# A change to a kernel

A Trainium2 kernel in Tile. Each change is traced through the code before it is run; then its result is given, and at the end why.

## The inputs

From the reference program:

~~~python
D_MODEL = 1024
BATCH = 1
SEQ = 1024
DEPTH = 1
GLA_HEADS = 4
GLA_KEY_DIM = D_MODEL // 2
GLA_VALUE_DIM = D_MODEL
GLA_HEAD_K = GLA_KEY_DIM // GLA_HEADS
GLA_HEAD_V = GLA_VALUE_DIM // GLA_HEADS
GATE_RANK = 16
GATE_NORMALIZER = 16.0
CHUNK = 64
POOL_GROUPS = 4
POOL_WIDTH = D_MODEL // 2
POOL_GROUP_W = POOL_WIDTH // POOL_GROUPS
POOL_OUT_GROUP_W = D_MODEL // POOL_GROUPS
POOL_WINDOWS = (2, 4, 8, 16)
N_BRANCHES = 2
D_FF = -(-8 * D_MODEL // (3 * 256)) * 256
IN_WIDTH = 2 * GLA_KEY_DIM + 2 * GLA_VALUE_DIM + 2 * GATE_RANK + POOL_WIDTH + N_BRANCHES * D_MODEL
EPS = 1e-6
kernel_name = "bidir_gla_pool_hybrid_block"
_drawn_inputs = setup_inputs
def setup_inputs(seed: int = 0) -> dict:
    key = jax.random.key(seed)
    ks = jax.random.split(key, 16)
    def nrm(k, shape, scale):
        return jax.random.normal(k, shape, jnp.float32) * scale
    return {
        'x': nrm(ks[0], (BATCH, SEQ, D_MODEL), 1.0),
        'norm_mix': 1.0 + nrm(ks[1], (DEPTH, D_MODEL), 0.05),
        'w_in': nrm(ks[2], (DEPTH, D_MODEL, IN_WIDTH), D_MODEL ** -0.5),
        'w_decay_up_fwd': nrm(ks[3], (DEPTH, GATE_RANK, GLA_KEY_DIM), GATE_RANK ** -0.5),
        'b_decay_fwd': nrm(ks[4], (DEPTH, GLA_KEY_DIM), 0.1),
        'w_decay_up_bwd': nrm(ks[5], (DEPTH, GATE_RANK, GLA_KEY_DIM), GATE_RANK ** -0.5),
        'b_decay_bwd': nrm(ks[6], (DEPTH, GLA_KEY_DIM), 0.1),
        'gla_norm': 1.0 + nrm(ks[7], (DEPTH, GLA_VALUE_DIM), 0.05),
        'w_branch_gla': nrm(ks[8], (DEPTH, GLA_VALUE_DIM, D_MODEL), GLA_VALUE_DIM ** -0.5),
        'w_pool_group': nrm(ks[9], (DEPTH, POOL_GROUPS, POOL_GROUP_W, POOL_OUT_GROUP_W), POOL_GROUP_W ** -0.5),
        'pool_scale': 1.0 + nrm(ks[10], (DEPTH, D_MODEL), 0.05),
        'w_out': nrm(ks[11], (DEPTH, D_MODEL, D_MODEL), D_MODEL ** -0.5),
        'norm_ffn': 1.0 + nrm(ks[12], (DEPTH, D_MODEL), 0.05),
        'w_ffn_in': nrm(ks[13], (DEPTH, D_MODEL, 2 * D_FF), D_MODEL ** -0.5),
        'w_ffn_out': nrm(ks[14], (DEPTH, D_FF, D_MODEL), D_FF ** -0.5),
        'norm_final': 1.0 + nrm(ks[15], (D_MODEL,), 0.05),
    }
def setup_inputs(seed=0):
    import zlib
    import numpy as np
    out = dict(_drawn_inputs(seed))
    spreads = {}
    factors = {'b_decay_fwd': 5.826,
     'b_decay_bwd': 5.618,
     'gla_norm': 3.698,
     'pool_scale': 3.761,
     'norm_ffn': 3.266}
    for name, (base, spread) in spreads.items():
        noise = np.random.default_rng([zlib.crc32(name.encode()), seed]).standard_normal(out[name].shape)
        drawn = base * np.exp(spread * noise) if base else spread * noise
        out[name] = __import__('jax').numpy.asarray(drawn.astype(out[name].dtype))
    for name, factor in factors.items():
        out[name] = (out[name] * factor).astype(out[name].dtype)
    return out
~~~

## The kernel

This version passes the check below. Parts that the changes do not touch are left out, as marked.

~~~python
from contextlib import ExitStack
from functools import partial
from itertools import chain, cycle
import concourse.bass as bass
import concourse.tile as tile
from concourse import mybir
from concourse.masks import make_identity
from concourse._compat import with_exitstack
F32 = mybir.dt.float32
F32R = mybir.dt.float32r
BF16 = mybir.dt.bfloat16
U8 = mybir.dt.uint8
AF = mybir.ActivationFunctionType
ALU = mybir.AluOpType
P = 128
D = 1024
SEQ = 1024
KT = D // P
NT = SEQ // P
HALF = 512
HEADS = 4
# ... lines 22 to 26 left out
SUB = 64
GROUPS = 4
WINDOWS = (2, 4, 8, 16)
PAD = 8
D_FF = 2816
FT = D_FF // P
EPS = 1e-6
Q0, K0, V0, R0 = 0, 512, 1024, 2048
LR0 = 3072
U0 = LR0 + 2 * RANK
GA0 = U0 + 512
GB0 = GA0 + D
INV_NORMALIZER = 1.0 / 16.0
PAIRS = FT // 2
# ... lines 41 to 46 stand in the diff
@with_exitstack
def kernel_body(
    ctx: ExitStack,
    tc: tile.TileContext,
    x: bass.AP,
    norm_mix: bass.AP,
    w_in: bass.AP,
    w_decay_up_fwd: bass.AP,
    b_decay_fwd: bass.AP,
    w_decay_up_bwd: bass.AP,
# ... lines 57 to 67 left out
):
    nc = tc.nc
    x, out = x[0], out[0]
    w_in, w_branch, w_out = w_in[0], w_branch_gla[0], w_out[0]
# ... lines 72 to 75 left out
    tmp = ctx.enter_context(tc.tile_pool(name="tmp", bufs=6))
    small = ctx.enter_context(tc.tile_pool(name="small", bufs=5))
    ps_mm = ctx.enter_context(tc.tile_pool(name="ps_mm", bufs=MM_BANKS, space=bass.MemoryType.PSUM))
    ps_g = ctx.enter_context(tc.tile_pool(name="ps_g", bufs=8 - MM_BANKS, space=bass.MemoryType.PSUM))
# ... lines 80 to 85 left out
    def slot(dtype=F32, shape=(2, HALF), s="slot"):
        return slots.tile([P, *shape], dtype, tag="slot", name=name(s))
# ... lines 88 to 93 left out
    def bank(pool, s="ps"):
        return pool.tile([P, HALF], F32, tag=pool.name, name=name(s))
# ... lines 96 to 112 left out
    for g, w in enumerate(WINDOWS):
# ... lines 114 to 119 left out
    side, aside = [], []
    pending, credit = [], [0.0]
    put_off = []
    def soon(delay, *steps):
        put_off.extend([delay, step] for step in steps)
    def settle():
        while put_off:
            put_off.pop(0)[1]()
    def pump(dt):
        for entry in put_off:
            entry[0] -= dt
        while put_off and put_off[0][0] <= 0:
            put_off.pop(0)[1]()
        if pending:
            credit[0] += dt
            if credit[0] >= 2:
                credit[0] = 0.0
                pending.pop(0)()
        if aside:
            aside[0][1] -= dt
            if aside[0][1] <= 0 and not pending:
                cost = next(aside[0][0], None)
                if cost is None:
                    aside.pop(0)
                else:
                    aside[0][1] += cost
# ... lines 146 to 148 left out
        while side and side[0][1] <= 0:
            try:
                side[0][1] += next(side[0][0])
            except StopIteration:
                side.pop(0)
    def begin(gen, delay=0.0):
        side.append([gen, delay])
    def finish_side():
        while side:
            for _ in side[0][0]:
                pass
            side.pop(0)
    def split_to(hi, lo, src, eng=nc.vector):
        nc.scalar.copy(hi, src)
        eng.tensor_tensor(lo, src, as_f32(hi), op=ALU.subtract)
    def load(src, kts, c0, width):
        per = min(HALF // width, kts)
        tiles = []
        for k0 in range(0, kts, per):
            raw = wts.tile([P, per, width], F32, tag="raw", name=name("raw"), bufs=4)
            nc.sync.dma_start(
                raw[:, :, :],
                src[k0 * P : (k0 + per) * P, c0 : c0 + width].rearrange("(k p) c -> p k c", p=P),
            )
            tiles.append(raw)
        return tiles
    class Weights:
        def __init__(self, tiles):
            self.per = tiles[0].shape[1]
            self.parts = []
            self.todo = [partial(self.split, raw) for raw in tiles]
            pending.extend(self.todo)
# ... lines 181 to 185 left out
        def finish(self):
            while len(self.parts) < len(self.todo):
                pending.pop(0)()
        def __call__(self, k):
            return tuple(t[:, k % self.per, :] for t in self.parts[k // self.per])
    class FirstWeights(Weights):
        def __init__(self, tiles, low):
            self.per, self.low = 2, low
            self.todo = tiles
            self.parts = [tuple(slot(F32R, (2, VL), s) for s in ("fwh", "fwl")) for _ in tiles]
# ... lines 196 to 198 left out
            return (partial(nc.vector.tensor_copy, hi, src),
                    partial(nc.gpsimd.tensor_tensor, lo, src, as_f32(hi), op=ALU.subtract))
        def split_low(self):
            for i, (hi, _) in enumerate(self.parts):
                nc.scalar.copy(hi[:, :, DV:], self.low[:, 2 * i : 2 * i + 2, :])
            for i, (hi, lo) in enumerate(self.parts):
                nc.gpsimd.tensor_tensor(
                    lo[:, :, DV:], self.low[:, 2 * i : 2 * i + 2, :], as_f32(hi[:, :, DV:]), op=ALU.subtract
                )
    order = []
# ... lines 209 to 215 stand in the diff
        src = next(order, None)
        if src is not None:
            loaded.append(load(*src))
    def prepare():
        if not loaded:
            fetch()
        if loaded:
            ready.append(Weights(loaded.pop(0)))
            credit[0] = -2.0
    def take(ahead=True):
        if not ready:
            prepare()
        w = ready.pop(0)
# ... lines 229 to 233 left out
    def products(ps, a, b, first=True, last=True, onto=False):
        for n, (i, j) in enumerate(((0, 0), (0, 1), (1, 0))):
            nc.tensor.matmul(ps, a[i], b[j], start=first and n == 0, stop=last and n == 2, skip_group_check=onto)
    def mm3(ps, a, b, first, last, onto=False):
        products(ps, a, b, first, last, onto)
        pump(ps.shape[-1] / HALF)
    class Activations:
        def __init__(self, s):
            self.s, self.tiles = s, {}
# ... lines 243 to 250 left out
    def feature_major(w, act, half, kts=KT):
        ps = bank(next(mm_banks))
# ... lines 253 to 255 left out
    def rms_scale(ms, width, s):
        rs = vec(width, s)
        nc.vector.tensor_scalar(rs[:, :], ms, EPS, None, op0=ALU.add)
# ... lines 259 to 271 left out
    def gain_and_split(ps, kp, t0, act, gain):
        c = slice((t0 % 4) * P, (t0 % 4 + 2) * P)
        both = range(2 * kp, 2 * kp + 2)
        srcs = [(ps[:, i * 2 * P : (i + 1) * 2 * P], gain[:, k : k + 1]) for i, k in enumerate(both)]
        for k, (src, g) in zip(both, srcs):
            nc.scalar.activation(act(k, t0 // 4)[0][:, c], src, AF.Copy, scale=g)
        for k, (src, g) in zip(both, srcs):
# ... lines 279 to 282 left out
    def to_features(xn, t0, act, gain, every):
        for kp in range(KT // 2):
            ps = bank(ps_g, "tr")
# ... lines 286 to 293 left out
    rows = [tmp.tile([n, P], F32, tag="t2", name="rows", padded_shape=[P, HALF + 2 * PAD]) for n in (8, n_rows)]
    uraw = slot(F32, (HEADS, 2, DK), "uraw")
    lraw = slot(F32, (KT, 2 * RANK), "lraw")
# ... lines 297 to 300 left out
    def load_up(i, d, w):
        r = 2 * RANK * i + RANK * d
        nc.sync.dma_start(uraw[r : r + RANK, :, d, :], w[0].rearrange("r (h c) -> r h c", h=HEADS))
    load_x(0)
    load_rows(rows[0], 0, norm_mix, 8)
    nc.sync.dma_start(lraw[:, :, :], w_in[:, LR0:U0].rearrange("(k p) c -> p k c", p=P))
    load_x(1)
    first_raw = load(*next(order))
    for t in (2, 3):
        load_x(t)
    for i, (v, n) in enumerate(vec_rows):
        load_rows(rows[1], sum(n for _, n in vec_rows[:i]), v, n)
# ... lines 313 to 322 left out
    def values(w, v, t):
        ps = bank(ps_mm)
        for kt in range(KT):
            mm3(ps[:, :DV], tokens(hT(kt, t // 4), t), w(kt), kt == 0, kt == KT - 1)
        split_to(*(part[:, t % 4, :] for part in v[t // 4]), ps[:, :DV])
    low_rows = slot(F32, (NT, 4, 2 * RANK), "lr")
    lrT = slot(F32R, (2, HALF), "lrT")
    up = slot(F32R, (HEADS, 2, DK), "up")
    low_banks = {}
    def put_values(v, t, ps):
        rs = raw_scales.get(t)
        hi, lo = (part[:, t % 4, :] for part in v[t // 4])
        low = ps[:, DV:VL].unsqueeze(1).broadcast_to([P, 4, 2 * RANK])
        if rs is None:
            nc.scalar.copy(hi, ps[:, :DV])
            nc.scalar.copy(low_rows[:, t, :, :], low)
# ... lines 339 to 345 left out
    def first_values(w, v, t):
        ps = bank(ps_mm)
        for kt in range(KT):
            mm3(ps[:, :VL], tokens(hT(kt, t // 4), t), w(kt), kt == 0, kt == KT - 1)
        put_values(v, t, ps)
    def transpose_low(t):
        half, i = t // 4, t % 4
        if i == 0:
            low_banks[half] = bank(ps_g, "lt")
        ps = low_banks[half]
        nc.tensor.transpose(ps[:, i * P : (i + 1) * P], low_rows[:, t, :, :].rearrange("p a r -> p (a r)"), ident[:, :])
        if i == 3:
            nc.scalar.copy(lrT[:, half, :], ps[:, :])
            nc.vector.tensor_tensor(lrT[64:96, half, :], ps[64:96, :], as_f32(lrT[64:96, half, :]), op=ALU.subtract)
    def up_weights():
        nc.scalar.copy(up[:, :, :, :], uraw[:, :, :, :])
# ... lines 362 to 365 left out
        for _ in range(n):
            nc.tensor.transpose(spun[:, :P], ident[:, :], ident[:, :])
    spun = bank(ps_mm, "spun")
# ... lines 369 to 374 left out
    vps = bank(ps_g, "vps")
    def vectors(i, at):
        n = cols[i].shape[1]
        nc.tensor.transpose(vps[:, at : at + n], rows[i][:, :], ident[:n, :n])
# ... lines 379 to 382 left out
    trs = [bank(ps_g, "tr") for _ in range(KT // 2)]
    def raw_transposes(t):
        for kp, ps in enumerate(trs):
# ... lines 386 to 392 left out
        ps = trs[k // 2]
        return ps[:, (k % 2) * 2 * P : (k % 2 + 1) * 2 * P], g_mix[:, k : k + 1], hT(k, 0)
    def raw_high(k):
        src, g, (hi, _) = raw_part(k)
        nc.scalar.activation(hi[:, : 2 * P], src, AF.Copy, scale=g)
    def raw_low(k):
        src, g, (hi, lo) = raw_part(k)
# ... lines 400 to 402 left out
    highs, lows = zip(*(w.split_values(i) for i in range(KT // 2)))
    for kp in range(KT // 2):
        for k in (2 * kp, 2 * kp + 1):
            raw_high(k)
        for i, k in enumerate((2 * kp, 2 * kp + 1)):
# ... lines 408 to 415 left out
    first_two = [bank(ps_mm) for _ in range(2)]
    terms = [(0, 0, 0)]
    for k in range(1, KT):
        terms += [(k, 0, 0), (k - 1, 1, 0)]
    terms += [(KT - 1, 1, 0)]
    terms += [None] + [(k, 0, 1) for i in (3, 0, 1, 2) for k in (2 * i, 2 * i + 1)]
    for n, term in enumerate(terms):
# ... lines 423 to 428 left out
        for t, ps in enumerate(first_two):
# ... lines 430 to 432 left out
    for kp, ps in enumerate(trs):
# ... lines 434 to 441 left out
    for d, w_up in enumerate((w_decay_up_fwd, w_decay_up_bwd)):
# ... lines 443 to 447 left out
    def spread_scales():
        scales_of.append(bank(ps_g, "sc"))
# ... lines 450 to 453 left out
    def mending(kp):
        hi, lo = (t[:, :, :] for t in hT.pair(kp, 0))
        def join():
            wholes[kp] = slot(s="hs")
            nc.vector.tensor_tensor(wholes[kp][:, :, :], as_f32(hi), as_f32(lo), op=ALU.add)
# ... lines 459 to 463 left out
        def cast():
            nc.scalar.copy(hi, wholes[kp][:, :, :])
# ... lines 466 to 468 left out
    for t in range(2, NT):
# ... lines 470 to 476 left out
        if t == 6:
            for _ in range(2):
                pending.pop(0)()
            steps = [(1, spread_scales)]
            for kp in range(KT // 2):
                steps += [(0.5 + 5 * kp + d, f) for d, f in zip((0, 1.8, 3.6, 5.2), mending(kp))]
            for delay, step in sorted(steps, key=lambda x: x[0]):
                soon(delay, step)
# ... lines 485 to 496 left out
    def flush(eng=nc.sync):
        while deferred:
            eng.dma_start(*deferred.pop(0))
    UP = (1, 6, 7, 4)
    FIRST = (1, 2, 5)
    add = partial(nc.vector.tensor_tensor, op=ALU.add)
    sub = partial(nc.vector.tensor_tensor, op=ALU.subtract)
    psub = partial(nc.gpsimd.tensor_tensor, op=ALU.subtract)
    padd = partial(nc.gpsimd.tensor_tensor, op=ALU.add)
# ... lines 506 to 513 left out
    def loading(srcs, tiles, blank=2):
        def loads():
            for t, src in zip(tiles, srcs):
                nc.sync.dma_start(t, src)
        yield loads, None, None
        for _ in range(blank):
            yield None, None, None
    def rows_of(w, k, left=False):
# ... lines 522 to 524 left out
        srcs = [both[:, :, i, :] if left else both[:, i, :, :] for i in range(2)]
        return (x11, x12, x21, x22), loading(srcs, [t[:, :, :] for t in raw])
# ... lines 527 to 538 left out
    def unit_jobs(n):
        raw = [slot(F32, (KT, P), "fraw")[:, :, :] for _ in range(2)]
# ... lines 541 to 544 left out
        for op, p, src in (
            (None, 4, a22), (None, 1, a11), (None, 2, a12), (partial(padd, a22, a21, a22), 5, a22),
            (partial(psub, a21, a11, a21), 7, a21), (partial(psub, a11, a22, a11), 6, a11),
            (partial(psub, a12, a12, a11), 3, a12),
        ):
            yield op, src, u_out[n][p]
    right = {}
    held = {}
    h_out = {(kp, j): dram.tile([P, 2, HALF], F32, name=f"h_out{kp}{j}") for kp in range(KT // 2) for j in range(2)}
    def whole_jobs():
        for (kp, j), dst in h_out.items():
            hi, lo = (as_f32(t[:, :, :]) for t in hT.pair(kp, j))
            yield partial(add, slot(s="hs")[:, :, :], hi, lo), None, dst[:, :, :]
    def wholes_of(c, *blocks):
        tiles = [slot(s="hs")[:, :, :] for _ in blocks]
        return tiles, loading([h_out[2 * i + c, j][:, :, :] for i, j in blocks], tiles, BLANK)
    def feature_jobs(c):
        def diff(dst, a, b, p=None):
            return partial(sub, dst, a, b), p and dst, p
        (b12, b11, b22), loads = wholes_of(c, (0, 1), (0, 0), (1, 1))
        yield from loads
        yield diff(b11, b12, b11)
        yield diff(b12, b22, b12)
        yield diff(b22, b22, b11, 6)
        yield None, b11, 5
        yield None, b12, 7
        held[c] = b22, diff
    def fourth_jobs(c):
        b22, diff = held.pop(c)
        (b21,), loads = wholes_of(c, (1, 0))
        yield from loads
        yield diff(b21, b21, b22, 4)
# ... lines 577 to 579 left out
        return slot(F32R, s="trl" if low else "trh")[:, :, :]
    def beside(jobs, every, put, lag, eng):
        casts, differ = [None] * lag, None
        puts = [[] for _ in range(put)]
        while True:
            job = next(jobs, None)
            if not any((job, *casts, differ, *puts)):
                return
            for pair in puts.pop(0):
                eng.dma_start(*pair)
            puts.append([])
            if differ:
                src, hi, dst = differ
                lo = part_for(src, True)
                nc.vector.tensor_tensor(lo, src, as_f32(hi), op=ALU.subtract)
                if len(src.shape) == 2:
                    puts[-1].append((dst[:, 1, :], as_f32(lo)))
                else:
                    right.setdefault(dst, []).append((hi, lo))
            differ, cast = None, casts.pop(0)
            if cast:
                src, dst = cast
                hi = part_for(src, False)
                nc.scalar.copy(hi, src)
                if len(src.shape) == 2:
                    eng.dma_start(dst[:, 0, :], as_f32(hi))
                differ = src, hi, dst
            casts.append(None)
            if job:
                op, src, dst = job
                if op:
                    op()
                if src is not None:
                    casts[-1] = src, dst
                elif dst is not None:
                    puts[-1].append((dst, op.args[0]))
            yield every
    def prepare_beside(jobs, every, put=PUT, lag=1, eng=nc.sync):
        aside.append([beside(chain(*jobs), every, put, lag, eng), every])
    def finish_beside():
        while aside:
# ... lines 621 to 627 stand in the diff
            if i not in ws:
                ws[i] = take(len(ready) < 2)
            ps = feature_major(ws[i], hT, half)
            nc.scalar.activation(dsts[i][:, half, :], ps[:, :], AF.Copy, scale=1.0 if i else DK**-0.5)
        return dsts
    def attention(h, q, k):
        qe = [slot(s="qe") for _ in range(2)]
        ke = [slot(s="ke") for _ in range(2)]
        fac = {}
        runs = ((1, 1), (0, 1), (0, 0), (1, 0))
        zs, las = {}, {}
        for half, d in runs:
            z = bank(ps_g, "z")
# ... lines 641 to 643 left out
            nc.vector.tensor_scalar(la[:, :], z[:, :], bias, 0.0, op0=ALU.add, op1=ALU.min)
            nc.scalar.activation(z[:, :], z[:, :], AF.Abs, bias=bias)
            zs[half, d] = z
            las[half, d] = la
            yield 1.3
        for run in runs:
            nc.scalar.activation(zs[run][:, :], zs[run][:, :], AF.Exp, scale=-1.0)
        if unscaled:
            unscaled.pop()()
        yield 3.5
        flush()
        for run in runs:
            nc.scalar.activation(zs[run][:, :], zs[run][:, :], AF.Ln, bias=1.0)
        yield 6.5
        totals = {}
        def sums(half, d):
            la, z = las[half, d], zs[half, d]
# ... lines 661 to 666 left out
            if d == 0:
                nc.vector.tensor_tensor_scan(cs[:, :], cy, la[:, :], 0.0, op0=ALU.mult, op1=ALU.add)
                nc.vector.tensor_copy(tot[:, :], cs3[:, :, SUB - 1])
            else:
                nc.vector.memset(cs[:, 0:1], 0.0)
                nc.vector.tensor_tensor_scan(
                    cs[:, 1:], la[:, : HALF - 1], cy[:, 1:], 0.0, op0=ALU.add, op1=ALU.mult
                )
                nc.vector.tensor_tensor(tot[:, :], cs3[:, :, SUB - 1], la3[:, :, SUB - 1], op=ALU.add)
            first = cs.rearrange("p (n a c) -> p n a c", a=2, c=SUB)[:, :, 0, :]
            tot2 = tot.rearrange("p (n a) -> p n a", a=2)
            nc.vector.tensor_tensor(first, first, tot2[:, :, 0:1].broadcast_to([P, 4, SUB]), op=ALU.subtract)
            totals[half, d] = tot
        def exponentials(half, d):
            cs, tot, e_q = zs[half, d], totals.pop((half, d)), qe[half]
# ... lines 682 to 687 left out
        def apply_decay(half, d):
            f, e_q, e_k = fac[half, d], qe[half], ke[half]
            f2 = f[:, :8].rearrange("p (n a) -> p n a", a=2)
            nc.vector.tensor_tensor(e_k[:, d, :], zs[half, d][:, :], k[:, half, :], op=ALU.mult)
# ... lines 692 to 702 left out
        def split_with(lows, hi, lo, src):
            nc.scalar.copy(hi, src)
# ... lines 705 to 709 left out
        def transposed_keys(half, d, lows=None):
            kp = bank(ps_g, "kp")
# ... lines 712 to 716 left out
        def advance(old, n, d, kt):
            kv = bank(ps_g, "kv")
# ... lines 719 to 723 left out
            else:
                nc.vector.scalar_tensor_tensor(
                    new, kv[:, :DV], after, old[:, :], op0=ALU.mult, op1=ALU.add
# ... lines 727 to 731 left out
        def scores(half, lows=None):
            sc = [bank(ps_g, "sc") for _ in range(2)]
# ... lines 734 to 764 left out
        while h not in v_heads:
            yield 0.5
        v = v_heads[h]
        def value(n):
            return tuple(part[:, n % 4, :] for part in v[n // 4])
# ... lines 770 to 772 left out
        for n in range(NT - 1, 0, -1):
# ... lines 774 to 778 left out
            while lows:
                lows.pop()()
# ... lines 781 to 797 left out
        for n in range(NT):
            half, i = n // 4, n % 4
            op = bank(ps_g, "op")
            products(op[:, :DV], tokens(p, n), value(n), last=False)
            terms = []
            if n < NT - 1:
                terms.append((chunk_of(qe, n, 1), sb[half][:, i, :]))
            if n > 0:
                terms.append((chunk_of(qe, n, 0), sf[:, :]))
            for j, (a, b) in enumerate(terms):
                if j == len(terms) - 1 and n < NT - 1:
                    state, old = advance(old, n, 0, kts[half, 0])
                    sf = s1((DV,), "sf")
# ... lines 811 to 816 stand in the diff
            if n == 0:
                yield 0.38
                kts[1, 0] = transposed_keys(1, 0)
            if n == 1:
                yield 0.75
                q_next = scores(1)
            if n == 3:
                p = q_next
            yield 1.02
        rs = rms_scale(ms[:, :], NT, "ors")
        if h == HEADS - 1:
            o_heads[h] = o
        def normalize():
# ... lines 830 to 832 left out
            if h < HEADS - 1:
                for half in range(2):
                    later(o_out[h][:, 4 * half : 4 * half + 4, :], o[half][:, :, :])
        unscaled.append(normalize)
        if h == HEADS - 1:
            unscaled.pop()()
    o_out = [dram.tile([P, NT, DV], F32, name=f"o_out{h}") for h in range(HEADS - 1)]
    def load_o(h):
        o_heads[h] = [slot(shape=(4, DV), s="ol") for _ in range(2)]
        for half in range(2):
            nc.sync.dma_start(o_heads[h][half][:, :, :], o_out[h][:, 4 * half : 4 * half + 4, :])
    for h in range(HEADS):
        qk = project_qk([(i, half) for i in range(2) for half in range(2)] if h else [(i, half) for half in (1, 0) for i in range(2)])
        begin(attention(h, *qk))
        if h == 0:
            prepare_beside(map(branch_jobs, range(4)), 6)
            prepare_beside([whole_jobs()], 4)
# ... lines 850 to 854 left out
        v_heads[h] = v
    class Unit:
        def __init__(self, w, cols):
            self.parts, self.srcs = {}, {}
            self.raw, self.w, self.cols = [], w, list(cols)
        def load(self):
            if self.cols:
                c0 = self.cols.pop(0)
                raw = slot(F32, (KT, P), "fraw")
                nc.sync.dma_start(raw[:, :, :], self.w[:, c0 : c0 + P].rearrange("(k p) c -> p k c", p=P))
                self.raw.append(raw)
        def block(self, i, j):
            return self.raw[i][:, 4 * j : 4 * j + 4, :]
        def combined(self, a, b, op):
            s = wts.tile([P, 4, P], F32, tag="raw", name=name("fs"), bufs=4)[:, :, :]
            nc.vector.tensor_tensor(s, a, b, op=op)
            return s
        def source(self, p):
            b = self.block
            if p in (1, 2, 4):
                return b(*{1: (0, 0), 2: (0, 1), 4: (1, 1)}[p])
            if p not in self.srcs:
                if p == 5:
                    args = b(1, 0), b(1, 1), ALU.add
                elif p == 6:
                    args = self.source(5), b(0, 0), ALU.subtract
                elif p == 7:
                    args = b(0, 0), b(1, 0), ALU.subtract
                else:
                    args = b(0, 1), self.source(6), ALU.subtract
                self.srcs[p] = self.combined(*args)
            return self.srcs[p]
        def step(self, p):
            src = self.source(p)
            hi = wts.tile([P, 4, P], F32R, tag="wh", name=name("wh"))[:, :, :]
            lo = wts.tile([P, 4, P], F32R, tag="wl", name=name("wl"))[:, :, :]
            split_to(hi, lo, src, nc.gpsimd)
            self.parts[p] = hi, lo
        def __call__(self, p, k):
            return tuple(t[:, k, :] for t in self.parts[p])
    def bank_of(z, p):
        if p == 1:
            z.u = bank(ps_mm)
        elif p == 5:
            z.x = bank(ps_g)
        return bank(ps_g) if p == 2 else z.u if p in UP else z.x
    class Ahead:
        def __init__(self, units, sequence):
            self.units, self.coming = units, list(sequence)
        def step(self):
            if not self.coming:
                return False
            n, p = self.coming.pop(0)
            self.units[n].step(p)
            if self.coming:
                n, p = self.coming[0]
                self.units[n].source(p)
            return True
    def run_of(n, first):
        return [(n, 1), (n, 5)] + [(n - 1, 4)] * (n > first) + [(n, p) for p in (6, 2, 3, 7)]
    def last_run(n):
        return run_of(n, 0)[:-3] + [(n, p) for p in (2, 7, 3, 4)]
    def steps_of(n, last=False):
        return [(n, p) for p in ((1, 5, 6, 2, 7, 3, 4) if last else (1, 5, 6, 2, 3, 4, 7))]
    def product(unit, p, ps, right):
        for k in range(4):
            mm3(
                ps[:, :], unit(p, k), tuple(t[:, k % 2, :] for t in right[p][k // 2]),
                k == 0 and p in FIRST, k == 3, p not in FIRST,
            )
    ob_out = {(i, half): dram.tile([P, 4, HALF], F32, name=f"ob_out{i}{half}") for i in range(2) for half in range(2)}
    gate_units = [(U0 + 2 * i * P, U0 + (2 * i + 1) * P) for i in range(2)]
    gate_units += [(c0 + 2 * i * P, c0 + (2 * i + 1) * P) for c0 in (GA0, GB0) for i in range(KT // 2)]
# ... lines 928 to 945 stand in the diff
        sr = t2(s="sr")
        nc.scalar.activation(sr[:, :], src, AF.Silu)
        tp = bank(ps_g, "tp")
        for i in range(4):
            nc.tensor.transpose(
                tp[:, i * P : (i + 1) * P],
                o_heads[j // 2][half][:, i, (j % 2) * P : (j % 2 + 1) * P], ident[:, :],
            )
        if j // 2 not in oT:
            oT[j // 2] = [slot(s="o") for _ in range(2)], []
        tiles, there = oT[j // 2]
        nc.vector.scalar_tensor_tensor(
            tiles[half][:, j % 2, :], tp[:, :], g_gla[:, j : j + 1], sr[:, :], op0=ALU.mult, op1=ALU.mult
        )
        there.append((j, half))
        if len(there) == 4:
            c = j // 2 % 2
            for half, t in enumerate(tiles):
                later(ob_out[j // 4, half][:, 2 * c : 2 * c + 2, :], t[:, :, :])
# ... lines 965 to 1041 stand in the diff
    def pooled(g, u, hi, lo):
        width = WINDOWS[g]
        n = HALF + 2 * PAD
        for half in range(2):
            s = t2(n, s="ws")
            nc.vector.tensor_tensor(s[:, 1:n], u[half][:, : n - 1], u[half][:, 1:n], op=ALU.add)
            yield 1
            lo_p, hi_p, step = 1, n, 1
            while 2 * step < width:
                a = t2(n, s="ws")
                lo_p, hi_p = lo_p + step, hi_p - step
                nc.vector.tensor_tensor(
                    a[:, lo_p:hi_p], s[:, lo_p - step : hi_p - step], s[:, lo_p + step : hi_p + step], op=ALU.add
                )
                yield 1
                s, step = a, 2 * step
# ... lines 1058 to 1064 left out
            nc.scalar.copy(hi[:, half, :], s[:, body])
# ... lines 1066 to 1095 left out
    def data_split(src):
        hi, lo = (slot(F32R, s=s)[:, :, :] for s in ("dh", "dl"))
        src = src[:, :, :]
        nc.scalar.copy(hi, src)
        soon(2, partial(nc.vector.tensor_tensor, lo, src, as_f32(hi), op=ALU.subtract))
# ... lines 1101 to 1109 left out
    def branch_sum(p, c):
# ... lines 1111 to 1113 left out
        elif p == 6:
# ... lines 1115 to 1117 left out
        elif p == 4:
            sub(b21, b21, t2s[c][:, :, :])
    def branch_piece(p, c):
        def load():
            if p in WEIGHT_A:
                i, j = WEIGHT_A[p]
                return weight_load(chunk(w_branch, j, i, c))
            return weight_load(s_out[p][:, 2 * c : 2 * c + 2, :])
# ... lines 1126 to 1128 left out
        def make(raw):
            b = {1: ob[0, 0], 2: ob[1, 0], 3: ob[1, 1], 4: ob[1, 0], 5: ob[0, 0], 6: t2s, 7: ob[0, 1]}[p][c]
            right = data_split(b)
            return weight_split(raw), right
        return load, sums, make
# ... lines 1134 to 1138 left out
    def merged_piece(p, c):
        def load():
            if p in WEIGHT_B:
                i, j = WEIGHT_B[p]
                return weight_load(chunk(w_out, i, j, c))
            return weight_load(t_wo[p][:, 2 * c : 2 * c + 2, :])
        def sums():
            def block(i, j):
                return merged[i, j][c][:, :, :]
            if p == 6:
                s3s.append(slot(s="s3"))
                sub(s3s[c][:, :, :], block(0, 0), block(1, 0))
                add(block(1, 0), block(1, 0), block(1, 1))
                sub(block(0, 0), block(1, 0), block(0, 0))
            elif p == 3:
# ... lines 1154 to 1157 left out
        return load, sums, make
# ... lines 1159 to 1162 left out
    def load_pooled(g):
        while g not in stored:
            next(side[0][0])
        pools[g] = [slot(F32R, s=s) for s in ("ph", "pl")]
        for n, t in enumerate(pools[g]):
# ... lines 1168 to 1175 left out
    def pooling():
        for g in range(GROUPS):
# ... lines 1178 to 1189 left out
            stored.add(g)
# ... lines 1191 to 1193 left out
    def finish_late():
        while late:
            late.pop(0)()
    class Gates:
        def __init__(self, n):
            self.unit = gunits[n]
            self.kind, self.at = ("u", n) if n < 2 else ("a", n - 2) if n < 6 else ("b", n - 6)
            self.rows, self.done = [], []
        def row(self, i):
            while len(self.rows) <= i:
                self.rows.append(slot(s="ga"))
            return self.rows[i]
        def run(self, p):
            ps = bank_of(self, p)
            product(self.unit, p, ps, right)
            ps = ps[:, :]
            finish_late()
            part = {1: (0, 0), 6: (0, 1), 5: (1, 1)}.get(p)
            if part:
                nc.scalar.copy(self.row(part[0])[:, part[1], :], ps)
                return
            i, half = {2: (0, 0), 3: (0, 1), 4: (1, 0), 7: (1, 1)}[p]
            done = self.row(i)[:, half, :]
            if p != 4:
                add(done, ps, done)
                ps = done
            if self.kind != "u":
                nc.scalar.activation(done, ps, AF.Sigmoid)
            elif p == 4:
                nc.scalar.copy(done, ps)
            self.done.append((i, half))
            if self.kind == "b" and p in (7, 4):
                for at in self.done:
                    self.pooling(*at)
                self.done = []
        def pooling(self, i, half):
            yb = bank(ps_g, "yb")
# ... lines 1231 to 1244 left out
    mm_banks = cycle([ps_mm] * MM_BANKS + [ps_g] * (8 - MM_BANKS))
    flush()
    zs = {}
    for n, run in enumerate(gate_runs):
        zs[n] = Gates(n)
        last = n == len(gate_units) - 1
        if n == 0:
            prepare_beside(map(output_jobs, range(4)), 2.8, eng=nc.scalar)
        if last:
            finish_beside()
        for at, (of, p) in enumerate(run):
            if not gates_ahead.step() and at in (5, 7):
                line_make()
            zs[of].run(p)
            if at in (1, 2) and not last:
                gunits[n + 1].load()
            if p in (7, 4):
                zs[of].store(int(p == 4))
            if at == 4:
# ... lines 1264 to 1266 left out
                if n == 6:
                    finish_side()
                    finish_beside()
                    prepare_beside(map(unit_jobs, range(READY)), 2.7, 1, 1, nc.scalar)
            if 5 <= n < 9 and at == 5:
                load_pool_weights(n - 5)
            elif n >= 6 and at == 2:
                split_pool_weights(n - 6)
            if n >= 6 and at == (0 if last else 3):
                load_pooled(n - 6)
            if last and at == 1:
# ... lines 1278 to 1281 left out
            elif last and at == 2:
# ... lines 1283 to 1288 left out
    U_BANKS = [ps_mm] * 3 + [ps_g]
    X_BANKS = [ps_g] * 4
    def project(base, products, collect, before, amid=None, first=FIRST, up=UP, pools_of=lambda p: U_BANKS if p == 1 else X_BANKS):
        banks = {}
        for at, p in enumerate(products):
            before(p)
            if p in first:
                banks[p in up] = [bank(pool) for pool in pools_of(p)]
            sums = banks[p in up]
            for c in range(2):
# ... lines 1299 to 1309 left out
                for m in range(4):
                    for k in range(2):
                        mm3(
                            sums[m][:, :], tuple(t[:, m * P : (m + 1) * P] for t in a[k]), b[k],
                            c == 0 and k == 0 and p in first, c == 1 and k == 1, p not in first,
# ... lines 1315 to 1322 left out
        for src, tiles in zip((sa_out, yb_out), gates[i, j]):
# ... lines 1324 to 1328 left out
    def merge(i, j, m, ps, s):
# ... lines 1330 to 1333 left out
        at = dst if (i, j) == (1, 1) else ps
        if s is not None:
            add(at, ps, s)
            ps = at
        nc.vector.tensor_tensor(at, ps, sa, op=ALU.mult)
        (padd if at is dst else add)(dst, at, yb)
    def collect_branch(p, m, ps):
        u, v = quarter(u2, m), quarter(v2, m)
        if p in (1, 6, 5):
            nc.scalar.copy(v if p == 5 else u, ps)
        else:
            i, j = {2: (0, 0), 7: (1, 1), 3: (0, 1), 4: (1, 0)}[p]
            merge(i, j, m, ps, {2: u, 7: v, 3: u}.get(p))
# ... lines 1347 to 1359 left out
    class ReadyUnit(Unit):
        def __init__(self, n):
            self.n, self.parts = n, {}
        def source(self, p):
            pass
        def step(self, p):
            hi = wts.tile([P, 4, P], F32R, tag="wh", name=name("wh"))[:, :, :]
            lo = wts.tile([P, 4, P], F32R, tag="wl", name=name("wl"))[:, :, :]
            for i, t in enumerate((hi, lo)):
                nc.sync.dma_start(as_f32(t), u_out[self.n][p][:, i, :].rearrange("p (k c) -> p k c", k=4))
            self.parts[p] = hi, lo
    units = [ReadyUnit(n) if n < READY else Unit(w_ffn_in, (f * P, D_FF + f * P)) for n, f in enumerate(f_order)]
# ... lines 1372 to 1375 left out
    units_ahead = Ahead(units, chain(
        unit_runs[0], [(2, 5), (0, 4), (1, 4), (2, 6), (2, 3), (2, 4), (2, 7)], *(steps_of(n, n == FT - 1) for n in range(3, FT))
    ))
    blocks, split_b, split_done = {}, {}, set()
    def cast_block(p, i, src):
        hi, lo = slot(F32R, s="gh"), slot(F32R, s="gl")
        split_b.setdefault(p, []).append((hi, lo))
        nc.scalar.copy(hi[:, :, :], src)
    def low_block(p, i, src, eng=nc.vector):
        hi, lo = split_b[p][i]
        eng.tensor_tensor(lo[:, :, :], src, as_f32(hi[:, :, :]), op=ALU.subtract)
        if i == 1:
            split_done.add(p)
    def features(half):
# ... lines 1390 to 1393 left out
        for k in range(KT):
            ps = bank(ps_g, "tr")
# ... lines 1396 to 1405 left out
            elif half and k == 6:
# ... lines 1407 to 1411 left out
            elif k % 2:
# ... lines 1413 to 1427 left out
        for p, b in ((7, block(0, 1, 0)), (7, block(0, 1, 1)), (4, block(1, 0, 0)), (4, block(1, 0, 1))):
            i = len(split_b.get(p, ()))
# ... lines 1430 to 1444 left out
    def two_scale(ms):
        rs = vec(1, "n3rs")
        nc.vector.tensor_scalar(rs[:, :], ms[:, 0:1], ms[:, 1:2], EPS, op0=ALU.add, op1=ALU.add)
# ... lines 1448 to 1452 left out
    def normed(keep=0):
        while len(unnormed) > keep:
            t = unnormed.pop(0)
            scaled.append((t, two_scale(mss[t])))
        while len(scaled) > keep:
            t, rs = scaled.pop(0)
# ... lines 1459 to 1461 left out
    def collect_out(p, m, ps):
        for i, j in {1: ((0, 0),), 6: ((0, 1),), 7: ((1, 0), (1, 1)), 5: ((0, 1), (1, 1)), 4: ((1, 0),), 2: ((0, 0),), 3: ((0, 1),)}[p]:
            xs = x2[4 * (1 - i) + m][:, COLS[j]]
            add(xs, ps, xs)
# ... lines 1466 to 1475 left out
    def before_out(p):
# ... lines 1477 to 1479 left out
        elif p == 5:
            for _ in range(2):
                units[2].load()
        elif p == 3:
            for _ in range(2):
                units_ahead.step()
    def amid_out(p):
        if p == 3:
            for _ in range(2):
                units_ahead.step()
# ... lines 1490 to 1495 left out
    class Gated:
        def __init__(self, unit, in_slot=False):
            self.unit, self.done = unit, set()
            self.g = slot(s="g") if in_slot else None
            if in_slot and unit is not units[2]:
                sums = slot(s="sums")
                self.gate, self.up = sums[:, 0, :], sums[:, 1, :]
            elif not in_slot:
                self.two_sums()
        def two_sums(self):
            self.gate, self.up = t2(s="gate")[:, :], t2(s="up")[:, :]
        def run(self, p):
            ps = bank_of(self, p)
            product(self.unit, p, ps, split_b)
            self.done.add(p)
            ps = ps[:, :]
            mul = partial(nc.vector.tensor_tensor, op=ALU.mult)
            if p == 1:
                self.sg = self.g[:, 0, :] if self.g else t2(s="sg")[:, :]
                nc.scalar.copy(self.sg, ps)
            elif p == 2:
                add(self.sg, ps, self.sg)
                nc.scalar.activation(self.sg, self.sg, AF.Silu)
            elif p == 6:
                nc.scalar.copy(self.gate, ps)
            elif p == 5:
                nc.scalar.copy(self.up, ps)
            elif p == 7:
                add(self.up, ps, self.up)
            elif p == 3:
                add(self.gate, ps, self.gate)
                nc.scalar.activation(self.gate, self.gate, AF.Silu)
            else:
                self.g = self.g or slot(s="g")
                mul(self.g[:, 0, :], ps, self.sg)
            if p in (3, 7) and {3, 7} <= self.done:
                self.g = self.g or slot(s="g")
                mul(self.g[:, 1, :], self.gate, self.up)
    def put_out(q, ga, gb):
        s12, s34 = slot(s="s12"), slot(s="s34")
        a11, a12, a21, a22 = ga[:, 0, :], gb[:, 0, :], ga[:, 1, :], gb[:, 1, :]
        nc.vector.tensor_tensor(s12[:, 0, :], a21, a22, op=ALU.add)
# ... lines 1538 to 1540 left out
        for p, src in ((1, a11), (6, s12[:, 1, :]), (2, a12), (5, s12[:, 0, :]), (3, s34[:, 1, :]), (7, s34[:, 0, :]), (4, a22)):
            nc.sync.dma_start(g_out[p][:, q, :], src)
    class OutSums:
        def __init__(self, q):
            self.q = q
            self.top, self.low = slot(s="wot"), slot(s="wol")
            for w, f in ((self.top, q), (self.low, PAIRS + q)):
                nc.sync.dma_start(w.rearrange("p a c -> p (a c)"), w_ffn_out[f * P : (f + 1) * P, :])
# ... lines 1549 to 1580 left out
    def split_piece(lows=None):
# ... lines 1582 to 1588 left out
        for src, eng in zip(loaded_pieces[n], (nc.vector, nc.gpsimd)):
# ... lines 1590 to 1592 left out
            else:
                nc.scalar.copy(hi[:, :c, :], src[:, :c, :])
# ... lines 1595 to 1598 left out
    zs = {n: Gated(units[n], True) for n in range(3)}
    out_sums, summing = [OutSums(0)], None
    early = {1: "l", 2: "l", 3: "s", 4: "l", 5: "s", 6: "ls"}
    done = {}
    for n, run in enumerate(unit_runs, 1):
# ... lines 1604 to 1610 left out
        for at, (of, p) in enumerate(run):
# ... lines 1612 to 1640 left out
        x2.append(slot(shape=(D,), s="x2"))
# ... lines 1642 to 1674 left out
        half, j = {1: (0, 0), 2: (0, 0), 6: (0, 1), 5: (1, 1), 7: (1, 1), 3: (0, 1), 4: (1, 0)}[p]
# ... lines 1676 to 1692 left out
    def closing_halves(ps):
# ... lines 1694 to 1698 left out
        for c, to, at in ((left, ps, left), (right_half, rest, left)):
# ... lines 1700 to 1711 left out
        part, rs = vec(1, "n3rs"), vec(1, "n3rs")
# ... lines 1713 to 1718 left out
    for at, p in enumerate(OUT_ORDER):
# ... lines 1720 to 1778 left out
~~~

## The check

Each version is built for the chip and then run in the instruction-level simulator with its race detector on. The run must end, and the outputs must be finite and agree with the reference within bounds. A version can fail by a data race, a semaphore race, a deadlock, NaN or inf, wrong values, a read of memory that it has not written, or a refusal by the build. The simulator fills memory that was never written with NaN and refuses most reads of bytes that still belong to an earlier tile. Tile gives a tile its slot at its first write; tiles of one tag take their slots in the order in which the code first writes them, while other ready work may be reordered; a deadlock over slots is found when the kernel is built.

## Change 1, to the kernel above

~~~diff
--- before.py
+++ after.py
@@ -41,6 +41,7 @@
 AHEAD = 4
 PUT = 3
 BLANK = 3
+PLAIN = 4
 POOLING = 1.75
 SLOTS = 39
 MM_BANKS = 3
@@ -209,7 +210,7 @@
     for h in range(HEADS):
         cols_of = [(Q0 + h * DK, DK), (K0 + h * DK, DK), (V0 + h * DV, DV)]
         order += [(w_in, KT, *c) for c in (cols_of if h else cols_of[2:] + cols_of[:2])]
-    order += [(w_in, KT, R0 + j * P, P) for j in range(KT - 2)]
+    order += [(w_in, KT, R0 + j * P, P) for j in range(PLAIN)]
     order = iter(order)
     loaded, ready = [], []
     def fetch():
@@ -621,7 +622,7 @@
             for _ in aside[0][0]:
                 pass
             aside.pop(0)
-    v_heads, o_heads, unscaled = {}, {}, []
+    v_heads, o_heads, unscaled, feature_line = {}, {}, [], []
     def project_qk(order):
         dsts, ws = [slot(s=n) for n in ("q", "k")], {}
         for i, half in order:
@@ -811,6 +812,13 @@
                     nc.scalar.activation(sf[:, :], state, AF.Copy, scale=factor(n + 1, 0, "before"))
                 nc.tensor.matmul(op[:, :DV], a, b, start=False, stop=j == len(terms) - 1)
             nc.vector.tensor_copy(o[half][:, i, :], op[:, :DV])
+            if h == HEADS - 1:
+                if not feature_line:
+                    finish_beside()
+                    feature_line.append(beside(
+                        chain(feature_jobs(0), feature_jobs(1), fourth_jobs(0), fourth_jobs(1)), 2, PUT, 1, nc.sync
+                    ))
+                next(feature_line[0])
             nc.scalar.activation(
                 op[:, DV:], op[:, :DV], AF.Square, scale=1.0 / 16.0, accum_out=ms[:, n : n + 1]
             )
@@ -928,18 +936,11 @@
     gunits = [Unit(w_in, cols) for cols in gate_units]
     gate_runs = [run_of(n, 0) for n in range(len(gate_units))]
     gate_runs[-1] = last_run(len(gate_units) - 1)
-    R_ORDER = (1, 2, 6, 5, 7, 3, 4)
-    class EarlyUnit(Unit):
-        def combined(self, a, b, op):
-            n = len(self.srcs)
-            if n % 2 == 0:
-                self.room = slot(F32, (2, 4, P), "fs2")
-            s = self.room[:, n % 2, :, :]
-            nc.vector.tensor_tensor(s, a, b, op=op)
-            return s
-    r_unit = EarlyUnit(w_in, (R0 + (KT - 2) * P, R0 + (KT - 1) * P))
-    gates_ahead = Ahead(gunits + [r_unit], chain(
-        ((len(gate_units), p) for p in R_ORDER), *(steps_of(n, n == len(gate_units) - 1) for n in range(len(gate_units)))
+    r_units = [Unit(w_in, [R0 + (PLAIN + 2 * i + c) * P for c in range(2)]) for i in range(2)]
+    R_ORDER = [(0, p) for p in (1, 2, 3, 6, 5, 7)] + [(1, 1), (0, 4)] + [(1, p) for p in (2, 6, 5, 7, 3, 4)]
+    n_gates = len(gate_units)
+    gates_ahead = Ahead(gunits + r_units, chain(
+        ((n_gates + n, p) for n, p in R_ORDER), *(steps_of(n, n == n_gates - 1) for n in range(n_gates))
     ))
     raw_r, oT = [], {}
     def gated(j, half, src):
@@ -965,77 +966,84 @@
     def put_by():
         if raw_r:
             gated(*raw_r.pop(0))
-    class Last:
-        def __init__(self):
+    class Rows:
+        def __init__(self, n):
+            self.n = n
             self.rows = [slot(s="r") for _ in range(2)]
+            self.onto = {2: (0, 0), 3: (0, 1), 7: (1, 1)} if n else {2: (0, 0), 6: (0, 1), 7: (1, 1)}
         def run(self, p):
-            ps = bank_of(self, p)
-            product(r_unit, p, ps, right)
+            ps = bank(ps_g) if p == 3 and not self.n else bank_of(self, p)
+            product(r_units[self.n], p, ps, right)
             ps = ps[:, :]
-            part = {1: (0, 0), 6: (0, 1), 5: (1, 1)}.get(p)
-            if part:
-                nc.scalar.copy(self.rows[part[0]][:, part[1], :], ps)
-                return
-            i, half = {2: (0, 0), 3: (0, 1), 4: (1, 0), 7: (1, 1)}[p]
-            if p != 4:
+            if p != 4 and p not in self.onto:
+                i, half = {1: (0, 0), 3: (0, 1), 6: (0, 1), 5: (1, 1)}[p]
+                nc.scalar.copy(self.rows[i][:, half, :], ps)
+                if p == 5 and not self.n:
+                    third = self.rows[0][:, 1, :]
+                    add(third, ps, third)
+                    self.gated(0, 1, third)
+            elif p == 4:
+                self.gated(1, 0, ps)
+            else:
+                i, half = self.onto[p]
                 done = self.rows[i][:, half, :]
                 add(done, ps, done)
-                ps = done
-            gated(KT - 2 + i, half, ps)
-    BY = 3
-    for j in range(KT - 2):
-        if j == BY:
+                if p != 6:
+                    self.gated(i, half, done)
+        def gated(self, i, half, src):
+            gated(PLAIN + 2 * self.n + i, half, src)
+    for j in range(PLAIN):
+        last = j == PLAIN - 1
+        if last:
             finish_side()
             finish_beside()
-            prepare_beside([feature_jobs(0), fourth_jobs(0), feature_jobs(1)], 2)
-        if 2 <= j <= 4:
-            load_o(j - 2)
+            aside.append([feature_line.pop(), 2])
+        if j % 2:
+            load_o(j // 2)
         w = take()
-        if j == 4:
+        if j == PLAIN - 2:
             for _ in range(2):
-                r_unit.load()
-        if j == 5:
+                r_units[0].load()
+        if last:
             for _ in range(2):
                 gates_ahead.step()
-        if j < BY:
+        else:
             whole_r = slot(s="r")
-        for n, half in enumerate((1, 0) if j == 5 else (0, 1)):
-            if j == 4 and n == 1:
-                for p in (5, 6, 7, 3):
-                    r_unit.source(p)
+        for n, half in enumerate((1, 0) if last else (0, 1)):
             ps = feature_major(w, hT, half)
             if n == 0:
                 flush()
-            if j < BY:
+            if not last:
                 nc.scalar.copy(whole_r[:, half, :], ps[:, :])
                 raw_r.append((j, half, whole_r[:, half, :]))
+                if j == PLAIN - 2:
+                    put_by()
             else:
                 put_by()
                 gated(j, half, ps[:, :])
-                if j == BY:
-                    put_by()
-            if j == 5 and n == 0:
-                for _ in range(2):
-                    gates_ahead.step()
-                for _ in range(2):
-                    gunits[0].load()
+                put_by()
+                if n == 0:
+                    for _ in range(2):
+                        gates_ahead.step()
     for p, i, half in ((1, 0, 0), (2, 1, 0), (3, 1, 1)):
         right[p] = [hT.pair(2 * i + c, half) for c in range(2)]
-    z = Last()
-    for at, p in enumerate(R_ORDER):
+    zs = {}
+    for at, (n, p) in enumerate(R_ORDER):
+        if at == 1:
+            load_o(2)
+        if p == 1:
+            zs[n] = Rows(n)
+        if at == 0:
+            for _ in range(2):
+                r_units[1].load()
+        if (n, p) == (0, 4):
+            for _ in range(2):
+                gunits[0].load()
         while len(right.get(p, ())) < 2:
             next(aside[0][0])
-        if p == 5:
-            finish_beside()
-            held_back = beside(fourth_jobs(1), 1, PUT, 1, nc.sync)
-            for _ in range(BLANK + 2):
-                next(held_back)
         gates_ahead.step()
-        z.run(p)
-        if p == 5:
-            for _ in held_back:
-                pass
-        if at == 0:
+        zs[n].run(p)
+        if at < 2:
             flush()
     finish_beside()
     sa_out, yb_out = (dram.tile([P, 2, KT, HALF], F32, name=n) for n in ("sa_out", "yb_out"))
~~~

### Trace

1. Hunks in order.
 - `PLAIN = 4`: a new constant.
 - `order +=` now loads 4 plain R column tiles instead of 6.
 - `feature_line` list added beside `unscaled`.
 - The attention loop of the last head starts a `beside` generator at n = 0 and advances it once per n. It touches `slot` tiles, `h_out` and `right`.
 - `EarlyUnit` and its one `r_unit` become two plain `Unit`s on the `raw` tag (bufs=4). `R_ORDER` becomes 14 (unit, p) pairs, and `Ahead` gets indices 10 and 11.
 - `Last` becomes `Rows(n)`: two `slot` rows, banks of ps_mm and ps_g. p = 3 of unit 0 gets its own ps_g bank.
 - The plain loop has 4 trips, with moved `load_o`, `put_by` and unit loads. The final loop runs 14 products and moves `load_o(2)`, `r_units[1].load()` and `gunits[0].load()`.

2. `PLAIN` and `order`. Columns 0 to 3 are plain. The units take `R0 + (PLAIN + 2 * i + c) * P`, which is columns 4, 5 and 6, 7. All eight are covered once, and `take()` is called 4 times for 4 queued loads. This closes.

3. `feature_line`. Does `finish_beside()` inside a side generator re-enter a running generator? In the printed part of `pump`, the `aside` step ends before the `while side` loop, and `beside` never calls `pump`, so no printed line re-enters it. Can `next(feature_line[0])` run out in 8 calls? `feature_jobs(0)` alone yields one load, three blanks and five jobs, and three more job lists follow, so it cannot. `whole_jobs` fills `h_out`, and `finish_beside()` exhausts it before the first load from `h_out` is issued. At j = 3 `finish_side()` precedes `feature_line.pop()`, so the list is filled by then.

4. Order of the right-hand sides. `right[p]` needs two entries in order c = 0, 1. The chain runs `feature_jobs(0)`, `feature_jobs(1)`, `fourth_jobs(0)`, `fourth_jobs(1)`, so `right[6]`, `[5]`, `[7]` and `[4]` each fill in that order. `held[c]` is set by the feature jobs before `fourth_jobs(c)` pops it. `while len(right.get(p, ())) < 2: next(aside[0][0])` pulls the rest when it is needed. `right[1]`, `[2]` and `[3]` are set directly from `hT.pair`.

5. `Ahead` sequence. Four steps run before the final loop: (0,1), (0,2), (0,3), (0,6). The source of (0,3) is built during step (0,2), and it builds 5, 6 and then 3. Source 7 is the fourth combined tile of unit 0, which matches `bufs=4`. At `at == 0` the step is (0,5). At `at == 1` the step is (0,7), followed by `source(1)` of unit 1, whose blocks were loaded at `at == 0`. At `at == 9` the last R step runs, followed by `gunits[0].source(1)`. `gunits[0].load()` ran at index 7, where the pair is (0,4). Each block load precedes its first use. The units' `raw` traffic against the left-out loads cannot be totalled from the printed lines.

6. Plain loop. `raw_r` gets two entries each for j = 0, 1, 2, which is six. `put_by` runs twice at j = 2 and four times at j = 3, so the list empties. `gated(0, ...)` at j = 2 needs `o_heads[0]`, loaded at j = 1. `gated(1, ...)`, `gated(2, ...)` and `gated(3, ...)` need heads 0 and 1; head 1 is loaded at j = 3 before any `put_by` there. Columns 4 and 5 need head 2, and `load_o(2)` at `at == 1` precedes the run of (0,2). Head 3 is set by `o_heads[h] = o`. These close.

7. Sums in `Rows`, leaving the banks aside. The wanted values are (0,0) = P1+P2, (0,1) = P1+P6+P5+P3, (1,1) = P1+P6+P7+P5 and (1,0) = P1+P6+P7+P4.
 - Unit 1, order 1, 2, 6, 5, 7, 3, 4: p = 6 copies P1+P6, p = 5 copies P5, p = 7 adds `z.u` to P5, p = 3 adds P5+P3 from `z.x`, and p = 4 reads `z.u`. All four agree.
 - Unit 0, order 1, 2, 3, 6, 5, 7, 4: p = 3 copies its bank to row (0,1), p = 6 adds P1+P6, and p = 5 adds P5 to `third` and gates it. The algebra agrees if the p = 3 bank holds P3 alone.

8. Does the p = 3 bank of unit 0 hold P3 alone? The bank is new: `ps = bank(ps_g) if p == 3 and not self.n else bank_of(self, p)`. The product is the unchanged function, whose flag is `k == 0 and p in FIRST`, with `FIRST = (1, 2, 5)`. For p = 3 the flag is False at k = 0, 1, 2 and 3. `mm3` passes it to `products`, where `start=first and n == 0` is False for all 12 matmuls. `skip_group_check=onto` is True because 3 is not in `FIRST`, so that check is switched off here. Previously p = 3 always ran on `z.x`, which p = 5 had opened with start set. Now no matmul opens this bank.

9. What is in the bank? ps_g has 8 − 3 = 5 banks under one tag, used many times by then. The recent users include the `tp` transposes of `gated` and the bank of p = 2. The Trainium skill's PSUM page says that a matmul without the first flag adds where the written bit is set and overwrites where it is clear, and that VectorE and ScalarE accesses do not change the bits. A previous owner that was a full 512-column product leaves every bit set, so all of P3 is added onto old sums. If the previous owner was four fp32 transposes that each clear the bank's bits, the last 128 columns stay set and are added to. On each of these histories part or all of the bank takes stale data.

10. Does the stale data reach the result? `nc.scalar.copy(self.rows[i][:, half, :], ps)` for p = 3 copies it into row (0,1). p = 6 and p = 5 add to it, and `self.gated(0, 1, third)` passes it through Silu into column 4, half 1. That is 128 features over 512 tokens, with an error of the order of old activations or scores. It flows through `ob_out` into the branch product.

11. Could it appear as a refusal instead? The accumulation is a read of bytes last written for another tile, so a checker that counts it as a tile read would stop there. With the written bits followed, the old values are finite and the sum is merely wrong. The old bank contents are results of earlier finite products, so NaN is not expected. The printed lines do not decide between these two, but the mechanism points first to wrong values.

12. Remaining places. `Rows.gated` calls the outer `gated`, because a class scope is not seen from inside a method. Two units' `z.u` banks are live together between (1,1) and (0,4): two of the three ps_mm banks. Slot pressure with 39 slots cannot be totalled from the printed lines.

13. Weighing. The missing start on the fresh p = 3 bank of unit 0 is met on every schedule. The possible slot deadlock is only unresolved. The forecast is finite but wrong values from stale PSUM sums, with a refusal of the stale accumulation as the second possibility.

Verdict before the run: it gives wrong values (chance of passing: 4 in 100).

### Result

The version read memory that it had not written, or went out of bounds.

~~~text
RuntimeError: Attempt to read data for psum tensor ps_758_3952 (id: 221) accessed memory that's potentially conflicting with
  - tp_727_3850 (line 96, id: 215)
~~~

## Trying a fix

Step 8 found this fault. In the message `ps_758_3952` is the p = 3 bank of unit 0, and `tp_727_3850` (line 96, id 215) is the transpose bank whose bytes its startless matmuls add to. The repair must start that product; `product` decides this.

~~~diff
--- before.py
+++ after.py
@@ -925,9 +925,10 @@
     def steps_of(n, last=False):
         return [(n, p) for p in ((1, 5, 6, 2, 7, 3, 4) if last else (1, 5, 6, 2, 3, 4, 7))]
-    def product(unit, p, ps, right):
+    def product(unit, p, ps, right, fresh=False):
+        opens = fresh or p in FIRST
         for k in range(4):
             mm3(
                 ps[:, :], unit(p, k), tuple(t[:, k % 2, :] for t in right[p][k // 2]),
-                k == 0 and p in FIRST, k == 3, p not in FIRST,
+                k == 0 and opens, k == 3, not opens,
             )
     ob_out = {(i, half): dram.tile([P, 4, HALF], F32, name=f"ob_out{i}{half}") for i in range(2) for half in range(2)}
@@ -973,6 +974,7 @@
             self.onto = {2: (0, 0), 3: (0, 1), 7: (1, 1)} if n else {2: (0, 0), 6: (0, 1), 7: (1, 1)}
         def run(self, p):
-            ps = bank(ps_g) if p == 3 and not self.n else bank_of(self, p)
-            product(r_units[self.n], p, ps, right)
+            fresh = p == 3 and not self.n
+            ps = bank(ps_g) if fresh else bank_of(self, p)
+            product(r_units[self.n], p, ps, right, fresh)
             ps = ps[:, :]
             if p != 4 and p not in self.onto:
~~~

The first of the 12 matmuls now starts the fresh bank, so it holds P3 alone and the group check is on for it. Every other caller keeps its flags, including unit 1, whose p = 3 adds to `z.x`. No tile is added, and the failing version already built and reached the simulator, so slots should hold. The remaining risk is a later fault in left-out lines that this stop hid. Chance of passing: 88 in 100.

The patched version passed the check.

The pass confirms that starting the p = 3 product of unit 0 is enough for the check, and that the group check accepts it. The patch cures the fault. It adds no tile and no dependency and gives up no part of the change. It needs no twin, since unit 1's p = 3 still adds onto the opened `z.x`. The patched version was not run on a chip.

## Why change 1 failed

A product that takes a fresh bank has to start it, unless the bank has been set to zero first. A matmul without the first flag adds to the stored value wherever the written bit is set, so it reads the bank. Before the change `bank_of` sent p = 3 to `z.x`, which p = 5 had opened.

A chip would be harmed. The Trainium skill's PSUM page says that an fp32 transpose sets the bit, so at least the last 128 columns left by four `tp` transposes would be added into P3, with no error. The size of the error was not measured.

The trace in hindsight. Steps 8 and 9 hold and decide the case. Step 11 went wrong: "The printed lines do not decide between these two, but the mechanism points first to wrong values". The check's text favours refusal: the simulator "refuses most reads of bytes that still belong to an earlier tile". Step 9 had already named `tp` as a possible earlier owner and had the unstarted matmul add, hence read. Refusal therefore comes before any comparison of outputs, and step 13 repeated the mistake by ranking it second.

Step 5 says that tile 7 "matches `bufs=4`". That settled little, since the other units' combined tiles and the `raw` loads share the tag.

The slot deadlock left open in step 12 did not appear: the patched version, which keeps the same slots, built and ran.

To carry over. When a product that used to add onto an opened PSUM bank is given a fresh bank, check that its own first matmul carries the start flag, or that the bank is set to zero before it. Under this check, an unstarted matmul whose group check is switched off, on a reused bank that the new tile has not yet written, is, where a written bit is set, a refused read of the earlier tile before it is a wrong value.
